# A change to a kernel

A Trainium2 kernel in Tile. Each change is traced through the code before it is run; then its result is given, and at the end why.

## The inputs

From the reference program:

~~~python
D_MODEL = 1024
BATCH = 1
SEQ = 256
DEPTH = 2
N_META = 16
CHUNK = 64
PAD_FRONT = (-N_META) % CHUNK
BRANCH_WIDTH = 512
N_BRANCH = 4
D_FF = 4 * D_MODEL
NORM_EPS = 1e-6
RET_HEADS = 4
RET_DK = 64
RET_DV = 128
RET_ROPE_BASE = 10000.0
S5_GROUP = 16
S5_GROUPS = BRANCH_WIDTH // S5_GROUP
S5_STATE = 64
SSD_HEADDIM = 64
SSD_HEADS = BRANCH_WIDTH // SSD_HEADDIM
SSD_GROUPS = 2
SSD_STATE = 128
SSD_CONV = 4
SSD_CONV_DIM = BRANCH_WIDTH + 2 * SSD_GROUPS * SSD_STATE
HG_HEADS = 4
HG_DK = BRANCH_WIDTH // HG_HEADS
HG_DV = BRANCH_WIDTH // HG_HEADS
IN_SIZES = (RET_HEADS * RET_DK, RET_HEADS * RET_DK, RET_HEADS * RET_DV, RET_HEADS * RET_DV,
            BRANCH_WIDTH,
            BRANCH_WIDTH, SSD_CONV_DIM, SSD_HEADS,
            HG_HEADS * HG_DK, HG_HEADS * HG_DK, HG_HEADS * HG_DV, HG_HEADS * HG_DV,
            N_BRANCH * D_MODEL)
IN_DIM = sum(IN_SIZES)
kernel_name = 'hybrid_ret_s5_ssd_hgrn2_trunk'
_first_inputs = setup_inputs
~~~

The reference program's inputs, by name, type and shape:

~~~text
x: float32 [1, 256, 1024]
meta_tokens: float32 [16, 1024]
w_in: float32 [2, 1024, 9736]
w_branch: float32 [2, 4, 512, 1024]
w_out: float32 [2, 1024, 1024]
norm_pre_mix: float32 [2, 1024]
norm_post_mix: float32 [2, 1024]
norm_pre_mlp: float32 [2, 1024]
norm_post_mlp: float32 [2, 1024]
w_up: float32 [2, 1024, 4096]
w_down: float32 [2, 4096, 1024]
ret_gn_w: float32 [2, 512]
s5_lam_re: float32 [2, 32, 64]
s5_lam_im: float32 [2, 32, 64]
s5_b_re: float32 [2, 32, 64, 16]
s5_b_im: float32 [2, 32, 64, 16]
s5_c_re: float32 [2, 32, 16, 64]
s5_c_im: float32 [2, 32, 16, 64]
s5_d: float32 [2, 512]
s5_log_step: float32 [2, 32]
s5_glu_w: float32 [2, 512, 1024]
s5_glu_b: float32 [2, 1024]
ssd_conv_w: float32 [2, 4, 1024]
ssd_conv_b: float32 [2, 1024]
ssd_dt_bias: float32 [2, 8]
ssd_a_log: float32 [2, 8]
ssd_d: float32 [2, 8]
ssd_norm_w: float32 [2, 512]
hgrn_lb: float32 [2, 512]
hgrn_norm_w: float32 [2, 512]
~~~

## The kernel

This version passes the check below. Parts that the changes do not touch are left out, as marked.

~~~python
from contextlib import ExitStack, nullcontext
import numpy as np
import concourse.bass as bass
import concourse.tile as tile
from concourse import mybir
from concourse._compat import with_exitstack
F32 = mybir.dt.float32
F32R = mybir.dt.float32r
I32 = mybir.dt.int32
AF = mybir.ActivationFunctionType
ALU = mybir.AluOpType
PSUM = bass.MemoryType.PSUM
D = 1024
DEPTH = 2
NMETA = 16
T = 272
NX = 256
EPS = 1e-6
CH = 64
O_RQ, O_RK, O_RV, O_RG = 0, 256, 512, 1024
O_S5, O_SZ, O_XBC, O_DT = 1536, 2048, 2560, 3584
O_HQ, O_HF, O_HI, O_HG = 3592, 4104, 4616, 5128
O_GATE = 5640
B_S5, B_HG, B_SSD, B_RET = 1, 3, 2, 0
def chunk_order():
    order = []
    for l in range(DEPTH):
        def win(off, n):
            return [("in", l, off + 128 * i) for i in range(n)]
        def gates(n):
            return win(O_GATE + n * D, 8)
        def branch(n):
            return [("br", l, n, m) for m in range(0, 8, 2)]
        order += win(O_HF, 4) + win(O_HQ, 4) + win(O_HI, 4) + win(O_XBC, 8) + win(O_S5, 4) + win(O_HG, 4)
        order += gates(B_HG) + win(O_SZ, 4) + branch(B_HG) + gates(B_SSD)
        order += win(O_RQ, 2) + win(O_RK, 2) + win(O_RV, 4) + branch(B_SSD) + win(O_RG, 4) + gates(B_RET)
        order += gates(B_S5) + [("glu", l, i) for i in range(4)] + branch(B_RET) + branch(B_S5)
        order += [("out", l, m) for m in range(8)]
        order += [("up", l, m) for m in range(32)]
        order += [("dn", l, m, c) for m in range(8) for c in range(4)]
    return order
ORDER = chunk_order()
GRP = 1
PARAMS = {}
# ... lines 45 to 50 left out
NPAR = _n
CONSTS = {}
# ... lines 53 to 57 left out
NCONST = _n
SSDC = {"inde": (0, 384), "indo": (384, 384), "rm": (768, 272), "rst": (1040, 272)}
NSSDC = 1312
NST, NHI, NLO = 3, 3, 2
PD, PS = 1500, 400
HN, FP = 3000, 3000
RES_DVE, RES_END = 6, 6
RES_PE = ("mb", "mb", "mc")
STORE = ((3, 5), (6, 8), (5, 6))
HOLD = 2
OK = 4
HL, EH = (2, 3), (3, 4)
AK, WARM = 5, 14
LH, LO, LU = (2,), (2,), (2,)
ENG = mybir.EngineType
LEVELS = (0, 1, 2, 4, 8, 16, 32)
def shape_constants():
    f = np.float32
    p = np.arange(128)
    c = np.zeros((128, NCONST), f)
    def put(name, a):
        o, w = CONSTS[name]
        c[:, o:o + w] = a
# ... lines 81 to 128 left out
def layout(inp):
# ... lines 130 to 158 left out
    def put(l, name, v):
        o, n = PARAMS[name]
        par[l, :, o:o + n] = v
    def cols(v):
        return v.reshape(-1, 128).T
    for l in range(DEPTH):
# ... lines 165 to 175 left out
        put(l, "s5d", np.tile(a["s5_d"][l].reshape(16, 32), (1, 4)).T)
        put(l, "lb0", cols(a["hgrn_lb"][0]))
        put(l, "lb1", cols(a["hgrn_lb"][1]))
    bc = np.zeros((DEPTH, 2, 64, 4, 4, 4, 2, 16), np.float32)
    for i, nm in enumerate(("s5_b_re", "s5_b_im", "s5_c_re", "s5_c_im")):
        v = a[nm].reshape(DEPTH, 4, 4, 2, *a[nm].shape[2:])
        v = v.transpose(0, 3, 4, 1, 2, 5) if i < 2 else v.transpose(0, 3, 5, 1, 2, 4)
# ... lines 183 to 192 left out
EXP_C = (1.9875691500e-4, 1.3981999507e-3, 8.3334519073e-3, 4.1665795894e-2, 1.6666665459e-1, 5.0000001201e-1)
MAGIC = 12582912.0
PIO2 = (1.5703125, 4.83751296997e-4, 7.54978995489e-8)
SIN_C = (-1.9515295891e-4, 8.3321608736e-3, -1.6666654611e-1)
COS_C = (2.443315711809948e-5, -1.388731625493765e-3, 4.166664568298827e-2)
GELU_A, GELU_B = 0.7978845608028654, 0.044715
class Net:
    def __init__(self, ctx, tc, io, dbg=None):
        self.tc, self.nc, self.io, self.dbg = tc, tc.nc, io, dbg or {}
        nc = self.nc
        pool = lambda n, b=1, **k: ctx.enter_context(tc.tile_pool(name=n, bufs=b, **k))
        self.cp = pool("cp")
        self.wp = pool("wp")
        self.xp = pool("xp")
        self.tp = pool("tp")
        self.sp = pool("sp")
        self.pg = pool("pg", 3, space=PSUM)
        self.pm = pool("pm", 2, space=PSUM)
        self.uid = 0
        self.h = self.cp.tile([128, 8, T], F32, name="h")
        self.cst = self.cp.tile([128, NCONST], F32, name="cst")
        self.par = self.cp.tile([128, DEPTH, NPAR], F32, name="par")
        self.lvl = self.cp.tile([128, len(LEVELS), 128], mybir.dt.uint8, name="lvl")
        hv = io["h"].rearrange("p (k t) -> p k t", k=8)
        with tc.high_priority(offset=30000):
            nc.sync.dma_start(out=self.par, in_=io["par"])
        with tc.high_priority(offset=10000):
            for k in range(0, 8, 2):
                nc.sync.dma_start(out=self.h[:, k:k + 2], in_=hv[:, k:k + 2])
        self.wi = 0
        self.wq = []
        self.hold = {}
    def slot(self, k, shape, dt=F32):
        self.uid += 1
        return self.tp.tile(shape, dt, tag=f"S{k}", bufs=1, name=f"S{k}_{self.uid}")
    def s5t(self, tag):
        self.uid += 1
        return self.xp.tile([128, 1088], F32, tag=tag, bufs=1, name=f"{tag}_{self.uid}")
    def load_after(self, out, in_, dep):
        self.nc.gpsimd.tensor_copy(out[(slice(None),) + (slice(0, 1),) * (len(out.shape) - 1)],
                                   dep[(slice(None),) + (slice(0, 1),) * (len(out.shape) - 1)])
        self.nc.scalar.dma_start(out=out, in_=in_)
    def t1(self, shape, dt=F32, tag="T1", bufs=6):
        self.uid += 1
        return self.sp.tile(shape, dt, tag=tag, bufs=bufs, name=f"{tag}_{self.uid}")
    def bank(self, tag="ma"):
        self.uid += 1
        return self.pm.tile([128, 512], F32, tag=tag, bufs={"ma": 2, "mb": 2, "mc": 1}[tag], name=f"{tag}_{self.uid}")
    def gbank(self):
        self.uid += 1
        return self.pg.tile([128, 512], F32, tag="g", name=f"g_{self.uid}")
    def c(self, name):
        o, w = CONSTS[name]
        return self.cst[:, o:o + w]
    def p(self, l, name, i=None):
        o, w = PARAMS[name]
        return self.par[:, l, o:o + w] if i is None else self.par[:, l, o + i:o + i + 1]
    def dump(self, name, ap):
        if name in self.dbg:
            self.nc.sync.dma_start(out=self.dbg[name], in_=ap)
    def behind(self, *key):
        return self.tc.issue_after(self.hold[key].ins) if key in self.hold else nullcontext()
    def chunk(self, *want):
        nc = self.nc
        assert ORDER[self.wi] == want, (ORDER[self.wi], want)
        if not self.wq:
            with self.tc.high_priority(offset=PD if self.wi else 20000):
                g = self.wi // GRP
                if g == 6:
                    lv = self.slot(7, [128, len(LEVELS), 128], I32)
                    nc.sync.dma_start(out=lv, in_=self.io["lvl"].rearrange("p (l s) -> p l s", l=len(LEVELS)))
                    nc.gpsimd.tensor_copy(self.lvl, lv)
                st = self.wp.tile([128, 1024], F32, tag="wst", bufs=NST, name=f"wst{g}")
                nc.sync.dma_start(out=st, in_=self.io["w"][g])
                self.wq = [st]
        st = self.wq.pop(0)
        with self.tc.high_priority(offset=PS):
            hi = self.wp.tile([128, 1024], F32R, tag="whi", bufs=NHI, name=f"whi{self.wi}")
            lo = self.wp.tile([128, 1024], F32R, tag="wlo", bufs=NLO, name=f"wlo{self.wi}")
            with self.behind(self.wi, 0):
                a = nc.scalar.activation(hi, st, AF.Copy)
            with self.behind(self.wi, 1):
                nc.vector.tensor_tensor(out=lo, in0=st, in1=hi.bitcast(F32), op=ALU.subtract)
            if self.wi == 0:
                self.begin = a
        self.wi += 1
        return hi, lo
    def gemm(self, out, w, wk, x, xk, n, start=True, stop=True, after=None, late=False):
        hi, lo = w
        at = x if callable(x) else lambda k: (x[0][:, k, x[2]], x[1][:, k, x[2]])
        for k in range(n):
            a = hi[:, (wk + k) * 128:(wk + k + 1) * 128]
            b = lo[:, (wk + k) * 128:(wk + k + 1) * 128]
            r, s = at(xk + k)
            st, en = start and k == 0, stop and k == n - 1
            with self.tc.issue_after(after[1].ins) if after and k == after[0] else nullcontext():
                self.nc.tensor.matmul(out, lhsT=a, rhs=r, start=st, stop=False)
            self.nc.tensor.matmul(out, lhsT=a, rhs=s, start=False, stop=False)
            if not late:
                end = self.nc.tensor.matmul(out, lhsT=b, rhs=r, start=False, stop=en)
        if late:
            for k in range(n):
                end = self.nc.tensor.matmul(out, lhsT=lo[:, (wk + k) * 128:(wk + k + 1) * 128], rhs=at(xk + k)[0],
                                            start=False, stop=stop and k == n - 1)
        return end
    def proj(self, l, off, x, n=T, late=False, after=None):
        ps = self.gbank()[:, :n]
        self.gemm(ps, self.chunk("in", l, off), 0, x, 0, 8, late=late, after=after)
        return ps
    def split(self, src, hi, lo, scale=1.0):
        nc = self.nc
        nc.scalar.activation(hi, src, AF.Copy, scale=scale)
        if scale == 1.0:
            nc.vector.tensor_tensor(out=lo, in0=src, in1=hi.bitcast(F32), op=ALU.subtract)
        else:
            nc.vector.scalar_tensor_tensor(out=lo, in0=src, scalar=scale, in1=hi.bitcast(F32), op0=ALU.mult,
                                           op1=ALU.subtract)
    def rsqrt(self, ps, n, r, eps=True, table=None):
        a = self.nc.scalar.activation(r, ps, AF.Ln, scale=1.0 / n, bias=self.eps if eps else 0.0)
        if table:
            with self.tc.issue_after(a.ins):
                self.tables(table)
        self.act = self.nc.scalar.activation(r, r, AF.Exp, scale=-0.5)
    def tables(self, name):
        self.tc.keep_in_program_order(self.nc.scalar.preload_act_table_set(name))
    def xhl(self, l, nm):
        return (self.xp.tile([128, 8, T], F32R, tag="xh", name=f"xh_{nm}{l}"),
                self.xp.tile([128, 8, T], F32R, tag="xl", name=f"xl_{nm}{l}"))
    def run(self):
        nc = self.nc
        self.eps = self.cp.tile([128, 1], F32, name="eps")
        nc.vector.memset(self.eps, EPS)
        nc.scalar.preload_act_table_set("natural_log")
        self.kpad = [self.cp.tile([128, 2, 384], F32, name=f"kpad{i}") for i in range(2)]
        self.onesr = self.cp.tile([128, 128], F32R, name="onesr")
        self.vpad = [self.cp.tile([128, 512], F32, name=f"vpad{i}") for i in range(2)]
# ... lines 329 to 332 left out
        z, ps = self.kpad[0][:, 0, T:384], self.bank("mc")[0:384 - T, 0:384 - T]
        for _ in range(WARM):
            nc.tensor.matmul(ps, lhsT=z, rhs=z, start=True, stop=True)
        for l in range(DEPTH):
            self.layer(l)
    def layer(self, l):
        nc = self.nc
        last = l == DEPTH - 1
        t0 = NMETA if last else 0
        N = T - t0
        full, sl = slice(0, T), slice(t0, T)
        h = self.h
        if l == 0:
            with self.tc.high_priority(offset=1440):
                nc.sync.dma_start(out=self.cst, in_=self.io["cst"])
            self.pre = self.pre_tiles(0, "npre", full, False)
            with self.tc.high_priority(offset=3000):
                for k in range(8):
                    for f in self.pre[2]:
                        f(k)
            self.hold.update({(2, 0): self.sq, (1, 1): self.add, (2, 1): self.add})
        nh, nl, _, ps = self.pre
        ps = ps()
        xh, xl = self.xhl(l, "u")
        r = self.t1([128, T], tag="rs", bufs=2)
        with self.tc.high_priority(offset=3000):
            self.rsqrt(ps, D, r, table="exp_and_others" if l == 0 else None)
            if l:
                self.tables("exp_and_others")
            if EH[l]:
                self.hold[self.wi + EH[l], 0] = self.act
        def norm():
            for k in range(8):
                u = self.t1([128, T], tag="sq", bufs=3)
                nc.vector.scalar_tensor_tensor(out=u, in0=h[:, k], scalar=self.p(l, "npre", k), in1=r, op0=ALU.mult,
                                               op1=ALU.mult)
                self.split(u, xh[:, k], xl[:, k])
        u_raw = lambda k: (nh(k), nl(k))
        u_all, u_sl = (xh, xl, full), (xh, xl, sl)
        hg = self.hgrn_in(l, u_raw, r, norm, t0)
        if l == 0:
            self.scalars()
        yhg = self.hgrn(l, hg)
        ysd = self.ssd(l, self.ssd_in(l, u_all))
        if l == 0:
            self.s5_params()
        s5y = self.s5(l, self.s5_in(l, u_all))
        g = self.gate_silu(l, O_HG, u_sl, N, 5)
        yhg = self.finish(l, "hg", yhg, self.hf(l, "hgn"), g, sl)
        G = self.gates(l, B_HG, u_sl, N, (3, 4))
        z = self.gate_silu(l, O_SZ, u_sl, N, 1)
        self.acc = self.xp.tile([128, 8, T], F32, tag="big", name=f"acc{l}")
        self.merge(l, B_HG, yhg, G, sl, True)
        ysd = self.ssd_fin(l, ysd, z, sl)
        if not last:
            idle, self.ahead = self.s5_prep(l + 1, 0)
        G = self.gates(l, B_SSD, u_sl, N, (10, 12))
        rt = self.ret_in(l, u_all, t0)
        self.merge(l, B_SSD, ysd, G, sl, False)
        yr = self.ret(l, rt)
        yr = self.finish(l, "ret", yr, self.hf(l, "gnw"), self.gate_silu(l, O_RG, u_sl, N, 5), sl)
        G = self.gates(l, B_RET, u_sl, N, (3, 4))
        G5 = self.gates(l, B_S5, u_sl, N, (10, 12))
        s5y = self.glu(l, s5y, (8, 2), sl)
        self.merge(l, B_RET, yr, G, sl, False)
        self.merge(l, B_S5, s5y, G5, sl, False)
        mh, ml = self.xhl(l, "m")
        for k in range(8):
            self.split(self.acc[:, k, sl], mh[:, k, sl], ml[:, k, sl], scale=0.5)
        first = []
        def project(m, ps):
            first.append(self.gemm(ps, self.chunk("out", l, m), 0, (mh, ml, sl), 0, 8,
                                   after=(OK, first[0]) if m == 1 else None, late=m in LO))
        mw, ps = self.sums_of(l, "npost", N, project)
        nh, nl, fs, ps2 = self.pre_tiles(l, "npm", sl, True)
        self.residual(mw, ps, sl, fs)
        if not last:
            self.fill(idle[0])
        ps = ps2()
        e4, e2 = (self.t1([128, T], tag=t, bufs=b)[:, :N] for t, b in (("e4", 1), ("tmp", 4)))
# ... lines 413 to 415 left out
        for m in range(32):
            ps = self.gbank()[:, :N]
            self.gemm(ps, self.chunk("up", l, m), 0, lambda k: (nh(k), nl(k)), 0, 8, late=m in LU)
            if m % 4 == 0:
                i = m // 2
                hid.append(tuple(self.slot(k, [128, 4, T], F32R) if k < 15 else
                                 self.xp.tile([128, 4, T], F32R, tag="yh", name=f"hid{l}") for k in (i, i + 1)))
# ... lines 423 to 425 left out
            nc.gpsimd.tensor_tensor(out=q, in0=a, in1=a, op=ALU.mult)
            self.split(q, hid[-1][0][:, m % 4, :N], hid[-1][1][:, m % 4, :N])
        def down(m, ps):
            for c in range(4):
                w = self.chunk("dn", l, m, c)
                for i in range(2):
                    a, b = hid[2 * c + i]
                    self.gemm(ps, w, 4 * i, (a, b, slice(0, N)), 0, 4, start=(c == 0 and i == 0),
                              stop=(c == 3 and i == 1))
        dw, ps = self.sums_of(l, "npom", N, down, e4)
        if last:
            fs = None
        else:
            self.pre = self.pre_tiles(l + 1, "npre", full, False)
            fs = self.pre[2]
        self.residual(dw, ps, sl, fs, eps=False)
        if not last:
            self.fill(idle[1])
    def pre_tiles(self, l, wname, sl, big):
# ... lines 445 to 452 left out
        acc, last, seen = self.t1([128, T], tag="ssq", bufs=2)[:, :n], {}, []
        def hi(k):
            nc.scalar.activation(nh(k), self.h[:, k, sl], AF.Copy, scale=self.p(l, wname, k))
        def sq(k):
            last["q"] = q = self.t1([128, T], tag="sq", bufs=3)[:, :n] if seen else acc
            self.sq = nc.scalar.activation(q, self.h[:, k, sl], AF.Square)
            if 0 < len(seen) < 7:
                e = nc.gpsimd if l or big else nc.vector
                self.add = e.tensor_tensor(out=acc, in0=acc, in1=q, op=ALU.add)
            seen.append(k)
        def lo(k):
            nc.vector.scalar_tensor_tensor(out=nl(k), in0=self.h[:, k, sl], scalar=self.p(l, wname, k),
                                           in1=nh(k).bitcast(F32), op0=ALU.mult, op1=ALU.subtract)
        def sums():
            ps = self.bank("ma")[:, :n]
            with self.tc.high_priority(offset=3000):
                nc.tensor.matmul(ps, lhsT=self.c("ones"), rhs=acc, start=True, stop=False)
                self.ones = nc.tensor.matmul(ps, lhsT=self.c("ones"), rhs=last["q"], start=False, stop=True)
            return ps
        return nh, nl, (hi, sq, lo), sums
    def sums_of(self, l, wname, N, mm, extra=None):
        nc = self.nc
        big = self.xp.tile([128, 8, T], F32, tag="big", name=f"big_{wname}{l}")
# ... lines 476 to 495 left out
    def fill(self, f):
        with self.tc.high_priority(offset=FP):
            f(self.tc.issue_after(self.ones.ins), self.tc.issue_after(self.act.ins))
    def residual(self, mw, ps, sl, fs, eps=True):
        nc = self.nc
        r = self.t1([128, T], tag="rs", bufs=2)[:, :sl.stop - sl.start]
        out = self.io["out"].rearrange("p (k t) -> p k t", k=8)
        def mul(e, k):
            e.tensor_tensor(out=mw[:, k], in0=mw[:, k], in1=r, op=ALU.mult)
        def add(e, k):
            e.tensor_tensor(out=self.h[:, k, sl], in0=self.h[:, k, sl], in1=mw[:, k], op=ALU.add)
# ... lines 507 to 542 left out
    def store(self, out, mw, sl, m, n):
        d = self.nc.sync.dma_start(out=out[:, 0:m], in_=mw[:, 0:m])
        for a, b in STORE:
            with self.tc.issue_after(d.ins):
                d = self.nc.sync.dma_start(out=out[:, a:b], in_=self.h[:, a:b, sl])
    def gates(self, l, n, u, N, gs):
        G = [self.slot(k, [128, 4, T]) for k in gs]
        for m in range(8):
            ps = self.proj(l, O_GATE + n * D + m * 128, u, N)
            self.nc.scalar.activation(G[m // 4][:, m % 4, :N], ps, AF.Tanh, scale=0.5)
        return G
    def merge(self, l, n, y, G, sl, first):
        nc = self.nc
        N = sl.stop - sl.start
        for m in range(8):
            g = G[m // 4][:, m % 4, :N]
            if m % 2 == 0:
                w = self.chunk("br", l, n, m)
            ps = self.gbank()[:, :N]
            self.gemm(ps, w, 4 * (m % 2), (y[0], y[1], sl), 0, 4)
            a = self.acc[:, m, sl]
            if first:
                nc.vector.scalar_tensor_tensor(out=a, in0=g, scalar=1.0, in1=ps, op0=ALU.add, op1=ALU.mult)
            else:
                t = self.t1([128, T], tag="tmp", bufs=4)[:, :N]
                nc.vector.scalar_tensor_tensor(out=t, in0=g, scalar=1.0, in1=ps, op0=ALU.add, op1=ALU.mult)
                nc.gpsimd.tensor_tensor(out=a, in0=a, in1=t, op=ALU.add)
    def gate_silu(self, l, off, u, N, k):
        nc = self.nc
        g = self.slot(k, [128, 4, T])[:, :, :N]
        for i in range(4):
            ps = self.proj(l, off + 128 * i, u, N)
            nc.scalar.activation(g[:, i], ps, AF.Tanh, scale=0.5)
            nc.vector.scalar_tensor_tensor(out=g[:, i], in0=g[:, i], scalar=1.0, in1=ps, op0=ALU.add, op1=ALU.mult)
        return g
    def ypair(self, l, nm):
        return (self.xp.tile([128, 4, T], F32R, tag="yh", bufs=1, name=f"yh_{nm}{l}"),
                self.xp.tile([128, 4, T], F32R, tag="yl", bufs=1, name=f"yl_{nm}{l}"))
    def turn(self, out, x, rhs=None):
        if rhs is None:
            self.nc.tensor.transpose(out, x, self.c("ident"))
        else:
            self.nc.tensor.matmul(out, lhsT=x, rhs=rhs, start=True, stop=True)
    def tokens(self, fm, rhs, dst01, dst2, tag="ma"):
        nc = self.nc
        ps = self.bank(tag).rearrange("p (s e) -> p s e", s=4)
        for s in range(2):
            self.turn(ps[:, s], fm[:, 128 * s:128 * s + 128], rhs)
        self.turn(ps[0:16, 2], fm[:, 256:272], rhs)
        nc.scalar.activation(dst01, ps[:, 0:2], AF.Copy)
        nc.scalar.activation(dst2, ps[0:16, 2], AF.Copy)
    def scores(self, *many, rows=128):
        nc = self.nc
        for s, (c0, q0) in enumerate(((0, 0), (272, 128), (416, 256))):
            for ps, k, q, base in many:
                b = slice(base, base + rows)
                nc.tensor.matmul(ps[:, c0:c0 + T - q0], lhsT=k[b, 128 * s:128 * s + 128], rhs=q[b, q0:T], start=True,
                                 stop=True)
    def attend(self, *many):
        nc = self.nc
        for s, (t, p0) in enumerate(((0, 0), (128, 272), (256, 416))):
            for out, v01, v2, P in many:
                nc.tensor.matmul(out[:, t:T], lhsT=v01[s] if s < 2 else v2, rhs=P[:, p0:p0 + T - t], start=s == 0,
                                 stop=s == 2)
    def total(self, ps, x):
        hi, lo = (self.t1([128, T], F32R, tag=t, bufs=b) for t, b in (("tmp", 4), ("sq", 3)))
        self.split(x, hi, lo)
        self.nc.tensor.matmul(ps, lhsT=self.onesr, rhs=hi, start=True, stop=False)
        self.nc.tensor.matmul(ps, lhsT=self.onesr, rhs=lo, start=False, stop=True)
    def headnorms(self, y, sq, r):
        nc = self.nc
        for hd in range(4):
            ps = self.bank()[:, :T]
            self.total(ps, sq[hd])
            a = nc.scalar.activation(r[:, hd], ps, AF.Copy)
        self.rsqrts([r[:, 0:2], r[:, 2:4]], 128, a)
        nc.vector.tensor_tensor(out=y, in0=y, in1=r, op=ALU.mult)
    def rsqrts(self, rs, n, after):
        sc = self.nc.scalar
        with self.tc.high_priority(offset=HN):
            for name, f, kw in (("natural_log", AF.Ln, dict(scale=1.0 / n, bias=self.eps)),
                                ("exp_and_others", AF.Exp, dict(scale=-0.5))):
                with self.tc.issue_after(after.ins):
                    t = sc.preload_act_table_set(name)
                with self.tc.issue_after(t.ins):
                    for r in rs:
                        after = sc.activation(r, r, f, **kw)
    def finish(self, l, nm, y, w, gate, sl):
        nc = self.nc
        yh, yl = self.ypair(l, nm)
        for i in range(4):
            yi = y[:, i, sl]
            nc.vector.scalar_tensor_tensor(out=yi, in0=yi, scalar=w[:, i:i + 1], in1=gate[:, i], op0=ALU.mult,
                                           op1=ALU.mult)
            self.split(yi, yh[:, i, sl], yl[:, i, sl])
        self.dump(f"y_{nm}h_{l}", yh.bitcast(F32))
        self.dump(f"y_{nm}l_{l}", yl.bitcast(F32))
        return yh, yl
    def hf(self, l, name):
        o, w = PARAMS[name]
        o -= PARAMS["gnw"][0]
        return self.half[:, l, o:o + w]
    def scalars(self):
# ... lines 646 to 649 left out
        self.half = self.cp.tile([128, DEPTH, n], F32, name="half")
        v.tensor_scalar(out=self.half, in0=self.par[:, :, o:o + n], scalar1=0.5, scalar2=None, op0=ALU.mult)
        e = self.cp.tile([128, 24], F32, name="lbt")
# ... lines 653 to 667 left out
        self.stp = self.cp.tile([128, DEPTH, 17], F32, name="stp")
        o = PARAMS["ls"][0]
        self.exp_acc(self.stp, self.par[:, :, o:o + 17], [DEPTH, 17])
    def exp_acc(self, out, src, shape):
# ... lines 672 to 674 left out
        w = self.sp.tile([128, 5, 34], F32, tag="ex", bufs=1, name=f"ex{self.uid}")
# ... lines 676 to 690 left out
    def s5_params(self):
        nc = self.nc
        v, g = nc.vector, nc.gpsimd
        DD = [128, DEPTH, 16]
# ... lines 695 to 699 left out
        def tt(o, a, b, op):
            g.tensor_tensor(out=o, in0=a, in1=b, op=op)
        def ts(o, a, s1, op0, s2=None, op1=None):
            if op1 is None:
                g.tensor_scalar(out=o, in0=a, scalar1=s1, scalar2=None, op0=op0)
            else:
                g.tensor_scalar(out=o, in0=a, scalar1=s1, scalar2=s2, op0=op0, op1=op1)
# ... lines 707 to 712 left out
        k, r, z, sn, cs = new(), new(), new(), new(), new()
# ... lines 714 to 757 left out
        pw = self.cp.tile([128, 2, 5, DEPTH, 16], F32, name="s5p")
# ... lines 759 to 762 left out
        def cmul(oR, oI, aR, aI, bR, bI):
            tt(oR, aR, bR, ALU.mult)
            tt(d, aI, bI, ALU.mult)
            tt(oR, oR, d, ALU.subtract)
            tt(oI, aR, bI, ALU.mult)
            tt(d, aI, bR, ALU.mult)
            tt(oI, oI, d, ALU.add)
        P = lambda i: (pw[:, 0, i], pw[:, 1, i])
# ... lines 771 to 775 left out
        c5 = self.cp.tile([128, 2, 4, DEPTH, 16], F32, name="s5c")
# ... lines 777 to 797 left out
        self.eb = self.cp.tile([128, 2, DEPTH, 16, 8], F32, name="s5eb")
        self.ea = self.cp.tile([128, 2, DEPTH, 16, 9], F32, name="s5ea")
# ... lines 800 to 824 left out
        m4 = self.cp.tile([128, DEPTH, 16], F32, name="s5m")
# ... lines 826 to 828 left out
    def s5_table(self, l, b, slot):
# ... lines 830 to 832 left out
        E = [slot[:, 288 * i:288 * i + 288].rearrange("p (q a b) -> p q a b", q=4, a=9) for i in range(2)]
        tm = slot[:, 576:864].rearrange("p (q a b) -> p q a b", q=4, a=9)
        A = [self.ea[:, r, l, pr].unsqueeze(3).to_broadcast(sh) for r in range(2)]
        B = [self.eb[:, r, l, pr].unsqueeze(2).to_broadcast(sh) for r in range(2)]
# ... lines 837 to 843 left out
    def s5_prep(self, l, b, after=None):
        nc = self.nc
        v, g = nc.vector, nc.gpsimd
        pr = slice(4 * b, 4 * b + 4)
        raw = self.s5t("s5a")
        with self.tc.issue_after(after.ins) if after else nullcontext():
            nc.scalar.dma_start(out=raw[:, 0:512], in_=self.io["bc"][l][:, 512 * b:512 * b + 512])
        R4 = raw[:, 0:512].rearrange("p (a q x) -> p a q x", a=4, q=4)
        def outer(e, f, x, out, tmp, r):
            n = f.shape[2]
            sh = [128, 4, n, 32]
            F = [f[:, i, :, l, pr].rearrange("p n q -> p q n").unsqueeze(3).to_broadcast(sh) for i in range(2)]
            X = [x[:, i].unsqueeze(2).to_broadcast(sh) for i in range(2)]
            e.tensor_tensor(out=out, in0=X[r], in1=F[0], op=ALU.mult)
            e.tensor_tensor(out=tmp, in0=X[1 - r], in1=F[1], op=ALU.mult)
            e.tensor_tensor(out=out, in0=out, in1=tmp, op=ALU.add if r else ALU.subtract)
        view = lambda a: a.rearrange("p (q n x) -> p q n x", q=4, n=4)
        bs = self.s5t("s5g")[:, 0:1024].rearrange("p (r q n x) -> p r q n x", r=2, q=4, n=4)
        for r in range(2):
            outer(v, self.c5, R4[:, 0:2], bs[:, r], view(raw[:, 512:1024]), r)
        slot = [self.s5t(t) for t in ("s5b", "s5c", "s5d")]
        tab = self.s5t("s5e")
        tab2 = slot[2][:, 0:512]
        E = self.s5_table(l, b, tab)
        cx = [c[:, 0:640].rearrange("p (q n x) -> p q n x", q=4, n=5) for c in slot[:2]]
        outer(v, self.pw[:, :, 1:5], R4[:, 2:4], cx[0][:, :, 1:5], view(raw[:, 512:1024]), 0)
        outer(g, self.pw[:, :, 1:5], R4[:, 2:4], cx[1][:, :, 1:5], view(tab2), 1)
        for r in range(2):
            nc.scalar.activation(cx[r][:, :, 0], R4[:, 2 + r], AF.Copy)
        st = slot[2][:, 512:1064].rearrange("p (r q c) -> p r q c", r=2, q=4)
        z = [slot[i][:, o:o + 272].rearrange("p (q c) -> p q c", q=4) for i, o in ((0, 640), (1, 768))]
        ki = slot[2][:, 0:512].rearrange("p (q s x) -> p q s x", q=4, s=4)
        bi = self.s5t("s5f")[:, 0:1024].rearrange("p (r q x) -> p r q x", r=2, q=4)
        nb = slot[1][:, 640:768].rearrange("p (q x) -> p q x", q=4)
        nc.scalar.activation(nb, bs[:, 1, :, 3], AF.Copy, scale=-1.0)
        def kd(pe=nullcontext(), act=nullcontext()):
            kp = self.bank("mc")[0:32].rearrange("p (q d x) -> p q d x", q=4, d=4)
            with pe:
                for q in range(4):
                    nc.tensor.matmul(kp[:, q], lhsT=bs[:, 0, q, 3], rhs=cx[0][:, q, 0:4], start=True, stop=False)
                    nc.tensor.matmul(kp[:, q], lhsT=nb[:, q], rhs=cx[1][:, q, 0:4], start=False, stop=True)
            for s in range(1, 4):
                g.memset(ki[32 * s:32 * s + 32, :, 0:s], 0.0)
            with act:
                for s in range(4):
                    nc.scalar.activation(ki[32 * s:32 * s + 32, :, s:4], kp[:, :, 0:4 - s], AF.Copy)
        def bt(pe=nullcontext(), act=nullcontext()):
            tp = [self.bank("mb").rearrange("p (q x) -> p q x", q=4) for r in range(2)]
            with pe:
                for r in range(2):
                    for q in range(4):
                        self.turn(tp[r][:, q], bs[:, r, q].rearrange("p s x -> p (s x)"))
            with act:
                for r in range(2):
                    nc.scalar.activation(bi[:, r], tp[r], AF.Copy)
        return (kd, bt), (bi, ki, cx, E, st, z)
    def s5_in(self, l, u):
        nc = self.nc
        uf = self.early[:, 0:4].rearrange("p a (c s) -> p a c s", s=4)
        for i in range(4):
            ps = self.proj(l, O_S5 + 128 * i, u)
            nc.scalar.activation(uf[:, i], ps.rearrange("p (c s) -> p c s", s=4), AF.Copy)
        W = self.slot(9, [128, 4, 4, 68])
        for q in range(4):
            for s in range(4):
                o, i = W[32 * s:32 * s + 32, :, q, :], uf[32 * q:32 * q + 32, :, :, s]
                if q % 2:
                    nc.vector.tensor_copy(o, i)
                else:
                    nc.scalar.activation(o, i, AF.Copy)
        return W.rearrange("p a q c -> p (a q) c")
    def s5(self, l, W):
        nc = self.nc
        yf = self.slot(6, [128, 2, 68, 4])
        for b in range(4):
            Y = self.cmy[:, 2:4].rearrange("p a (q c) -> p (a q) c", q=4)
            if l and b == 0:
                prep = self.ahead
            else:
                fs, prep = self.s5_prep(l, b, self.decay if l and b == 1 else self.begin)
                for f in fs:
                    f()
            self.s5_run(l, b, W, prep, Y[:, 4 * (b % 2):4 * (b % 2) + 4])
            if b == 1:
                for i, ps in enumerate(self.s5_out(Y)):
                    nc.scalar.activation(yf[:, i], ps, AF.Copy)
        gh, gl = self.slot(9, [128, 4, T], F32R), self.slot(7, [128, 4, T], F32R)
        cs = lambda a: a.rearrange("p (c s) -> p c s", s=4)
        for i in range(2):
            self.split(yf[:, i], cs(gh[:, i]), cs(gl[:, i]))
        for i, ps in enumerate(self.s5_out(Y)):
            self.split(ps, cs(gh[:, 2 + i]), cs(gl[:, 2 + i]))
        return gh, gl
    def s5_run(self, l, b, W, prep, Y):
        nc = self.nc
        v, g = nc.vector, nc.gpsimd
        bi, ki, cx, E, st, z = prep
        pr = slice(4 * b, 4 * b + 4)
        V = []
        for r in range(2):
            vp = self.bank("mb")[:, :T].rearrange("p (q c) -> p q c", q=4)
            for q in range(4):
                nc.tensor.matmul(vp[:, q], lhsT=bi[:, r, q], rhs=W[:, 4 * b + q], start=True, stop=True)
            V.append(vp)
        eR, eI = E
        ta = self.slot(7, [128, 4, 4, 68])
        a1, a2, a3, a4 = (ta[:, i] for i in range(4))
        v.tensor_tensor(out=a1, in0=V[0], in1=eR, op=ALU.mult)
        v.tensor_tensor(out=a2, in0=V[1], in1=eI, op=ALU.mult)
        v.tensor_tensor(out=a3, in0=V[1], in1=eR, op=ALU.mult)
        v.tensor_tensor(out=a4, in0=V[0], in1=eI, op=ALU.mult)
        g.tensor_tensor(out=a1, in0=a1, in1=a2, op=ALU.add)
        v.tensor_tensor(out=a3, in0=a3, in1=a4, op=ALU.subtract)
        m4 = a2
        g.tensor_scalar(out=m4, in0=self.m4[:, l, pr].unsqueeze(2).to_broadcast([128, 4, 68]), scalar1=1.0, scalar2=None,
                        op0=ALU.mult)
        g.memset(m4[:, :, 0:1], 0.0)
        fl = lambda a: a.rearrange("p q c -> p (q c)")
        for zz, aa in zip(z, (a1, a3)):
            v.tensor_tensor_scan(out=fl(zz), data0=fl(m4), data1=fl(aa), initial=0.0, op0=ALU.mult, op1=ALU.add)
        g.memset(st[:, :, :, 0:1], 0.0)
        sR, sI = st[:, 0, :, 1:69], st[:, 1, :, 1:69]
        g.tensor_tensor(out=a1, in0=z[0], in1=eR, op=ALU.mult)
        v.tensor_tensor(out=a2, in0=z[1], in1=eI, op=ALU.mult)
        v.tensor_tensor(out=sR, in0=a1, in1=a2, op=ALU.subtract)
        g.tensor_tensor(out=a3, in0=z[0], in1=eI, op=ALU.mult)
        v.tensor_tensor(out=a4, in0=z[1], in1=eR, op=ALU.mult)
        v.scalar_tensor_tensor(out=sI, in0=a3, scalar=-1.0, in1=a4, op0=ALU.mult, op1=ALU.subtract)
        du = a1
        g.tensor_tensor(out=du, in0=W[:, pr], in1=self.p(l, "s5d")[:, pr].unsqueeze(2).to_broadcast([128, 4, 68]),
                        op=ALU.mult)
        yp = self.bank("mb")[:, :T].rearrange("p (q c) -> p q c", q=4)
        for q in range(4):
            nc.tensor.matmul(yp[:, q], lhsT=ki[:, q].rearrange("p s x -> p (s x)"), rhs=W[:, 4 * b + q],
                             start=True, stop=False)
            for r in range(2):
                nc.tensor.matmul(yp[:, q], lhsT=cx[r][:, q, 1:5].rearrange("p s x -> p (s x)"),
                                 rhs=st[:, r, q, 0:68], start=False, stop=(r == 1))
        v.tensor_tensor(out=Y, in0=yp, in1=du, op=ALU.add)
    def s5_out(self, Y):
        nc = self.nc
        Y = Y.rearrange("p q c -> p (q c)")
        nc.scalar.activation(Y, Y, AF.Gelu_apprx_tanh)
        G = Y.rearrange("p (a q c) -> p a q c", a=2, q=4)
        out = []
        for a in range(2):
            ps = self.bank("mb")[:, :T].rearrange("p (s c) -> p s c", s=4)
            for s in range(4):
                for q in range(4):
                    nc.tensor.matmul(ps[32 * q:32 * q + 32, s], lhsT=self.c("ident")[:, 32 * s:32 * s + 32],
                                     rhs=G[:, a, q], start=True, stop=True)
            out.append(ps.rearrange("p s c -> p c s"))
        return out
    def glu(self, l, x, ks, sl):
        nc = self.nc
        N = sl.stop - sl.start
        yh, yl = (self.slot(k, [128, 4, T], F32R) for k in ks)
        t = self.slot(6, [128, 4, T])[:, :, :N]
        hb = self.hf(l, "glub")
        for m in range(4):
            w = self.chunk("glu", l, m)
            pa, pb = self.gbank()[:, :N], self.gbank()[:, :N]
            self.gemm(pa, w, 0, (*x, sl), 0, 4)
            self.gemm(pb, w, 4, (*x, sl), 0, 4)
            a, th = t[:, 2 * (m % 2)], t[:, 2 * (m % 2) + 1]
            nc.scalar.activation(a, pa, AF.Identity, scale=0.5, bias=hb[:, m:m + 1])
            nc.scalar.activation(th, pb, AF.Tanh, scale=0.5, bias=hb[:, 4 + m:5 + m])
            nc.vector.scalar_tensor_tensor(out=a, in0=th, scalar=1.0, in1=a, op0=ALU.add, op1=ALU.mult)
            self.split(a, yh[:, m, sl], yl[:, m, sl])
        self.dump(f"y_s5h_{l}", yh.bitcast(F32))
        self.dump(f"y_s5l_{l}", yl.bitcast(F32))
        return yh, yl
    def hgrn_in(self, l, raw, r, norm, t0):
        nc = self.nc
        v, g = nc.vector, nc.gpsimd
        F = self.slot(0, [128, 4, T])
        kgs, qs, qgs = (self.slot(k, [128, 4, T]) for k in (1, 2, 3))
        KG, Q, QG = ([a[:, 0:2], a[:, 2:4]] for a in (kgs, qs, qgs))
        y = self.slot(8, [128, 4, T])
        for i in range(4):
            second = l == 0 and i == 1
            ps = self.proj(l, O_HF + 128 * i, raw, late=i in LH or second, after=(AK, self.ones) if second else None)
            f = F[:, i]
# ... lines 1027 to 1051 left out
    def hgrn(self, l, hg):
# ... lines 1053 to 1058 left out
        slot, at = self.slot(5, [128, 1088]), 0
# ... lines 1060 to 1068 left out
        PP = [self.slot(6 + hp, [128, 2, 432]) for hp in range(2)]
# ... lines 1070 to 1151 left out
    def ssd_in(self, l, u):
        nc = self.nc
        v, g = nc.vector, nc.gpsimd
        self.early = self.xp.tile([128, 8, T], F32, tag="big", name=f"early{l}")
        wd = self.sp.tile([128, 8, 8], F32, tag="wd", bufs=1, name=f"wd{l}")
        with self.tc.issue_after(self.begin.ins):
            nc.scalar.dma_start(out=wd, in_=self.io["wdt"][l].rearrange("p (k h) -> p k h", k=8))
        wdh = self.wp.tile([128, 1024], F32R, tag="whi", bufs=NHI, name=f"wdh{l}")
        wdl = self.wp.tile([128, 1024], F32R, tag="wlo", bufs=NLO, name=f"wdl{l}")
# ... lines 1161 to 1164 left out
        ps = self.gbank()[:, :T]
        self.gemm(ps, (wdh, wdl), 0, u, 0, 8)
        dtb = self.p(l, "dtb")
        s1 = self.xp.tile([128, 4, T], F32, tag="yh", name=f"dts{l}")
# ... lines 1169 to 1171 left out
        nc.scalar.activation(ab, ps, AF.Abs, bias=dtb)
        nc.scalar.activation(dt, ps, AF.Relu, bias=dtb)
# ... lines 1174 to 1179 left out
        sca, slot = self.slot(9, [128, 2, 384]), self.xp.tile([128, 1088], F32, tag="yl", name=f"dtc{l}")
# ... lines 1181 to 1188 left out
        LR = self.slot(12, [128, 1088], F32R)
        L = [LR[:, 384 * i:384 * i + 384] for i in range(2)]
        R = LR[:, 768:768 + T]
# ... lines 1192 to 1202 left out
        dk = self.sp.tile([128, 3, 8], F32, tag="dk", bufs=1, name=f"dk{l}")
        tp = self.bank("mb").rearrange("p (s h r) -> p s h r", s=4, h=8)
# ... lines 1205 to 1211 left out
        self.cmy = self.slot(11, [128, 4, T])
# ... lines 1213 to 1236 left out
    def ssd(self, l, sd):
        nc = self.nc
        v, g = nc.vector, nc.gpsimd
        L, R, xs, bm, cm, v01, v2 = sd
        yt = self.slot(0, [128, 4, T])
        sm = self.early[:, 4:8].rearrange("p a t -> p (a t)")[:, 0:864].rearrange("p (g c) -> p g c", g=2)
        for gr in range(2):
            ps = self.bank("mb")[:, :432]
            self.scores((ps, bm[:, gr], cm[:, gr], 0))
            v.tensor_tensor(out=sm[:, gr], in0=ps, in1=self.c("m432"), op=ALU.mult)
        for gr in range(2):
            mts = (2 * gr, 2 * gr + 1)
            EE = [self.slot(13 + mt % 2, [128, 2, 432]) for mt in mts]
            for hh in range(2):
                sg = [self.bank("mb")[:, :432] for _ in mts]
                self.scores(*[(p, L[hh], R, 32 * mt) for p, mt in zip(sg, mts)], rows=32)
                for p, ee in zip(sg, EE):
                    E = ee[:, hh]
                    nc.scalar.activation(E, p, AF.Relu, scale=-1.0)
                    self.decay = nc.scalar.activation(E, E, AF.Exp, scale=-1.0)
                    g.tensor_tensor(out=E, in0=E, in1=sm[:, gr], op=ALU.mult)
            for ee, mt in zip(EE, mts):
                yp = self.bank("mb")[:, :T]
                self.attend(*[(yp[64 * hh:64 * hh + 64], [v01[:, s, 2 * mt + hh] for s in range(2)], v2[:, 2 * mt + hh],
                               ee[:, hh]) for hh in range(2)])
                v.scalar_tensor_tensor(out=yt[:, mt], in0=xs[:, mt], scalar=self.hf(l, "sd")[:, mt:mt + 1], in1=yp,
                                       op0=ALU.mult, op1=ALU.add)
        return yt
    def ssd_fin(self, l, yt, z, sl):
        nc = self.nc
        v, g = nc.vector, nc.gpsimd
        yh, yl = self.ypair(l, "ssd")
        N = sl.stop - sl.start
        r, sq = (self.slot(k, [128, 4, T])[:, :, :N] for k in (13, 14))
        for gr in range(2):
            for tl in range(2):
                mt = 2 * gr + tl
                y = yt[:, mt, sl]
                v.tensor_tensor(out=y, in0=y, in1=z[:, mt], op=ALU.mult)
                nc.scalar.activation(sq[:, mt], y, AF.Square)
            g.tensor_tensor(out=sq[:, 2 * gr], in0=sq[:, 2 * gr], in1=sq[:, 2 * gr + 1], op=ALU.add)
            ps = self.bank("ma")[:, :N]
            nc.tensor.matmul(ps, lhsT=self.c("ones"), rhs=sq[:, 2 * gr], start=True, stop=True)
            a = nc.scalar.activation(r[:, gr], ps, AF.Copy)
        self.rsqrts([r[:, 0], r[:, 1]], 256, a)
        for mt in range(4):
            y = yt[:, mt, sl]
            v.scalar_tensor_tensor(out=y, in0=y, scalar=self.p(l, "ssdn", mt), in1=r[:, mt // 2], op0=ALU.mult,
                                   op1=ALU.mult)
            self.split(y, yh[:, mt, sl], yl[:, mt, sl])
        self.dump(f"y_ssdh_{l}", yh.bitcast(F32))
        self.dump(f"y_ssdl_{l}", yl.bitcast(F32))
        return yh, yl
    def ret_in(self, l, u, t0):
        nc = self.nc
        g = nc.gpsimd
        qk = self.slot(1, [128, 4, T])
        if t0:
            g.memset(qk[:, 0:2, 0:t0], 0.0)
        for i in range(4):
            a = t0 if i < 2 else 0
            ps = self.proj(l, (O_RQ, O_RQ + 128, O_RK, O_RK + 128)[i], (u[0], u[1], slice(a, T)), T - a)
            nc.scalar.activation(qk[:, i, a:T], ps, AF.Copy)
        rot = [self.slot(k, [128, 4, T]) for k in (8, 2)]
        for i in range(2):
            self.load_after(rot[i], self.io["rot"].rearrange("p (c k t) -> p c k t", c=2, k=4)[:, i], qk[:, 0:1, 0:1])
        sw = self.slot(13, [128, 4, T])
        qf, k = self.slot(14, [128, 4, T]), self.kpad[1]
        q = qf[:, 0:2]
        for i in range(4):
            ps = self.bank()[:, :T]
            nc.tensor.matmul(ps, lhsT=self.c("swap"), rhs=qk[:, i], start=True, stop=True)
            nc.vector.tensor_tensor(out=sw[:, i], in0=ps, in1=rot[1][:, i], op=ALU.mult)
            g.tensor_tensor(out=qk[:, i], in0=qk[:, i], in1=rot[0][:, i], op=ALU.mult)
            g.tensor_tensor(out=q[:, i] if i < 2 else k[:, i - 2, 0:T], in0=qk[:, i], in1=sw[:, i], op=ALU.add)
        v01, v2 = self.slot(0, [128, 2, 4, 128]), self.vpad[0].rearrange("p (i e) -> p i e", i=4)
        for i in range(4):
            ps = self.proj(l, O_RV + 128 * i, u)
            fm = qf[:, 2 + i % 2]
            nc.scalar.activation(fm, ps, AF.Copy)
            self.tokens(fm, self.c("cen"), v01[:, :, i], v2[0:16, i])
        return q, k, v01, v2
    def ret(self, l, rt):
        nc = self.nc
        q, k, v01, v2 = rt
        y = self.slot(13, [128, 4, T])
        PP = [self.slot(k, [128, 2, 432]) for k in (8, 2)]
        sq, r = self.slot(11, [128, 4, T]), self.slot(1, [128, 4, T])
        for pair in range(2):
            ps = [self.bank()[:, :432] for _ in range(2)]
            self.scores(*[(p, k[:, pair], q[:, pair], 64 * i) for i, p in enumerate(ps)], rows=64)
            for i, p in enumerate(ps):
                nc.vector.tensor_tensor(out=PP[pair][:, i], in0=p, in1=self.c("m432"), op=ALU.mult)
            for i in range(2):
                hd = 2 * pair + i
                yp = self.bank("mb")[:, :T]
                self.attend((yp, [v01[:, s, hd] for s in range(2)], v2[:, hd], PP[pair][:, i]))
                nc.scalar.activation(sq[:, hd], yp, AF.Square)
                nc.scalar.activation(y[:, hd], yp, AF.Copy)
        self.headnorms(y, [sq[:, hd] for hd in range(4)], r)
        return y
@with_exitstack
def trunk(ctx, tc, io, dbg=None):
    Net(ctx, tc, io, dbg).run()
def kernel(**inputs):
    import concourse.bacc as _bacc
    from concourse.bass_utils import run_bass_kernel_spmd as _run
    nc = _bacc.Bacc("TRN2", target_bir_lowering=False, num_devices=1)
    arrays = {f"in_{k}": v for k, v in layout(inputs).items()}
    io = {k[3:]: nc.dram_tensor(k, v.shape, mybir.dt.from_np(v.dtype), kind="ExternalInput").ap()
          for k, v in arrays.items()}
    io["out"] = nc.dram_tensor("out_0", (128, 8 * NX), F32, kind="ExternalOutput").ap()
    with tile.TileContext(nc, schedule_with_timeline_sim=True) as tc:
        trunk(tc, io)
    r = _run(nc, [arrays], core_ids=[0])
# ... lines 1352 to 1354 left out
~~~

## The check

Each version is built for the chip and then run in the instruction-level simulator with its race detector on. The run must end, and the outputs must be finite and agree with the reference within bounds. A version can fail by a data race, a semaphore race, a deadlock, NaN or inf, wrong values, a read of memory that it has not written, or a refusal by the build. The simulator fills memory that was never written with NaN and refuses most reads of bytes that still belong to an earlier tile. Tile gives a tile its slot at its first write; tiles of one tag take their slots in the order in which the code first writes them, while other ready work may be reordered; a deadlock over slots is found when the kernel is built.

## Change 1, to the kernel above

~~~diff
--- before.py
+++ after.py
@@ -68,6 +68,7 @@
 OK = 4
 HL, EH = (2, 3), (3, 4)
 AK, WARM = 5, 14
+S5_AT = (0, 3, 5, 8), 10
 LH, LO, LU = (2,), (2,), (2,)
 ENG = mybir.EngineType
 LEVELS = (0, 1, 2, 4, 8, 16, 32)
@@ -222,6 +223,8 @@
         self.wi = 0
         self.wq = []
         self.hold = {}
+        self.stages = []
+        self.last = None
     def slot(self, k, shape, dt=F32):
         self.uid += 1
         return self.tp.tile(shape, dt, tag=f"S{k}", bufs=1, name=f"S{k}_{self.uid}")
@@ -255,6 +258,8 @@
     def chunk(self, *want):
         nc = self.nc
         assert ORDER[self.wi] == want, (ORDER[self.wi], want)
+        while self.stages and self.stages[0][0] <= self.wi:
+            self.stages.pop(0)[1]()
         if not self.wq:
             with self.tc.high_priority(offset=PD if self.wi else 20000):
                 g = self.wi // GRP
@@ -294,6 +299,7 @@
             for k in range(n):
                 end = self.nc.tensor.matmul(out, lhsT=lo[:, (wk + k) * 128:(wk + k + 1) * 128], rhs=at(xk + k)[0],
                                             start=False, stop=stop and k == n - 1)
+        self.last = end
         return end
     def proj(self, l, off, x, n=T, late=False, after=None):
         ps = self.gbank()[:, :n]
@@ -376,7 +382,7 @@
         ysd = self.ssd(l, self.ssd_in(l, u_all))
         if l == 0:
             self.s5_params()
-        s5y = self.s5(l, self.s5_in(l, u_all))
+        self.s5(l, self.s5_in(l, u_all))
         g = self.gate_silu(l, O_HG, u_sl, N, 5)
         yhg = self.finish(l, "hg", yhg, self.hf(l, "hgn"), g, sl)
         G = self.gates(l, B_HG, u_sl, N, (3, 4))
@@ -384,8 +390,6 @@
         self.acc = self.xp.tile([128, 8, T], F32, tag="big", name=f"acc{l}")
         self.merge(l, B_HG, yhg, G, sl, True)
         ysd = self.ssd_fin(l, ysd, z, sl)
-        if not last:
-            idle, self.ahead = self.s5_prep(l + 1, 0)
         G = self.gates(l, B_SSD, u_sl, N, (10, 12))
         rt = self.ret_in(l, u_all, t0)
         self.merge(l, B_SSD, ysd, G, sl, False)
@@ -393,7 +397,10 @@
         yr = self.finish(l, "ret", yr, self.hf(l, "gnw"), self.gate_silu(l, O_RG, u_sl, N, 5), sl)
         G = self.gates(l, B_RET, u_sl, N, (3, 4))
         G5 = self.gates(l, B_S5, u_sl, N, (10, 12))
-        s5y = self.glu(l, s5y, (8, 2), sl)
+        assert not self.stages
+        s5y = self.glu(l, self.s5_end(), (8, 2), sl)
+        if not last:
+            idle, self.ahead = self.s5_prep(l + 1, 0)
         self.merge(l, B_RET, yr, G, sl, False)
         self.merge(l, B_S5, s5y, G5, sl, False)
         mh, ml = self.xhl(l, "m")
@@ -915,25 +922,36 @@
     def s5(self, l, W):
         nc = self.nc
         yf = self.slot(6, [128, 2, 68, 4])
-        for b in range(4):
-            Y = self.cmy[:, 2:4].rearrange("p a (q c) -> p (a q) c", q=4)
+        Y = self.cmy[:, 2:4].rearrange("p a (q c) -> p (a q) c", q=4)
+        now = {}
+        def prep(b):
             if l and b == 0:
-                prep = self.ahead
+                now["fs"], now["prep"] = (), self.ahead
             else:
-                fs, prep = self.s5_prep(l, b, self.decay if l and b == 1 else self.begin)
-                for f in fs:
-                    f()
-            self.s5_run(l, b, W, prep, Y[:, 4 * (b % 2):4 * (b % 2) + 4])
+                now["fs"], now["prep"] = self.s5_prep(l, b, self.decay if l and b == 1 else self.begin)
+        def products(b):
+            for f in now["fs"]:
+                f(self.tc.issue_after(self.last.ins))
+        def states(b):
+            now["run"] = self.s5_run(l, b, W, now["prep"], Y[:, 4 * (b % 2):4 * (b % 2) + 4])
+            next(now["run"])
+        def outputs(b):
+            next(now["run"])
             if b == 1:
                 for i, ps in enumerate(self.s5_out(Y)):
                     nc.scalar.activation(yf[:, i], ps, AF.Copy)
-        gh, gl = self.slot(9, [128, 4, T], F32R), self.slot(7, [128, 4, T], F32R)
-        cs = lambda a: a.rearrange("p (c s) -> p c s", s=4)
-        for i in range(2):
-            self.split(yf[:, i], cs(gh[:, i]), cs(gl[:, i]))
-        for i, ps in enumerate(self.s5_out(Y)):
-            self.split(ps, cs(gh[:, 2 + i]), cs(gl[:, 2 + i]))
-        return gh, gl
+        def end():
+            gh, gl = self.slot(9, [128, 4, T], F32R), self.slot(7, [128, 4, T], F32R)
+            cs = lambda a: a.rearrange("p (c s) -> p c s", s=4)
+            for i in range(2):
+                self.split(yf[:, i], cs(gh[:, i]), cs(gl[:, i]))
+            for i, ps in enumerate(self.s5_out(Y)):
+                self.split(ps, cs(gh[:, 2 + i]), cs(gl[:, 2 + i]))
+            return gh, gl
+        self.s5_end = end
+        for b in range(4):
+            for at, f in zip(S5_AT[0], (prep, products, states, outputs)):
+                self.stages.append((self.wi + b * S5_AT[1] + at, lambda f=f, b=b: f(b)))
     def s5_run(self, l, b, W, prep, Y):
         nc = self.nc
         v, g = nc.vector, nc.gpsimd
@@ -943,7 +961,8 @@
         for r in range(2):
             vp = self.bank("mb")[:, :T].rearrange("p (q c) -> p q c", q=4)
             for q in range(4):
-                nc.tensor.matmul(vp[:, q], lhsT=bi[:, r, q], rhs=W[:, 4 * b + q], start=True, stop=True)
+                with self.tc.issue_after(self.last.ins):
+                    nc.tensor.matmul(vp[:, q], lhsT=bi[:, r, q], rhs=W[:, 4 * b + q], start=True, stop=True)
             V.append(vp)
         eR, eI = E
         ta = self.slot(7, [128, 4, 4, 68])
@@ -972,14 +991,17 @@
         du = a1
         g.tensor_tensor(out=du, in0=W[:, pr], in1=self.p(l, "s5d")[:, pr].unsqueeze(2).to_broadcast([128, 4, 68]),
                         op=ALU.mult)
+        yield
         yp = self.bank("mb")[:, :T].rearrange("p (q c) -> p q c", q=4)
         for q in range(4):
-            nc.tensor.matmul(yp[:, q], lhsT=ki[:, q].rearrange("p s x -> p (s x)"), rhs=W[:, 4 * b + q],
-                             start=True, stop=False)
+            with self.tc.issue_after(self.last.ins):
+                nc.tensor.matmul(yp[:, q], lhsT=ki[:, q].rearrange("p s x -> p (s x)"), rhs=W[:, 4 * b + q],
+                                 start=True, stop=False)
             for r in range(2):
                 nc.tensor.matmul(yp[:, q], lhsT=cx[r][:, q, 1:5].rearrange("p s x -> p (s x)"),
                                  rhs=st[:, r, q, 0:68], start=False, stop=(r == 1))
         v.tensor_tensor(out=Y, in0=yp, in1=du, op=ALU.add)
+        yield
     def s5_out(self, Y):
         nc = self.nc
         Y = Y.rearrange("p q c -> p (q c)")
@@ -1321,7 +1343,7 @@
         q, k, v01, v2 = rt
         y = self.slot(13, [128, 4, T])
         PP = [self.slot(k, [128, 2, 432]) for k in (8, 2)]
-        sq, r = self.slot(11, [128, 4, T]), self.slot(1, [128, 4, T])
+        sq, r = self.slot(4, [128, 4, T]), self.slot(1, [128, 4, T])
         for pair in range(2):
             ps = [self.bank()[:, :432] for _ in range(2)]
             self.scores(*[(p, k[:, pair], q[:, pair], 64 * i) for i, p in enumerate(ps)], rows=64)
~~~

### Trace

1. Hunks in order.
 - `S5_AT = (0, 3, 5, 8), 10`: new constant.
 - `__init__`: adds `self.stages` and `self.last`.
 - `chunk`: runs due stages before it loads a weight.
 - `gemm`: stores its final matmul in `self.last`.
 - `layer`: `s5` no longer returns a value; `s5_prep(l + 1, 0)` moves from after `ssd_fin` to after `glu`; `self.s5_end()` supplies `glu`'s input.
 - `s5`: becomes a list of stages over S6, S7, S9, S11, tags `s5a` to `s5g`, and banks `mb`, `mc`.
 - `s5_run`: becomes a generator with two yields, plus `issue_after` edges on some matmuls.
 - `ret`: `sq` moves from S11 to S4.

2. Stage indices. In `ORDER`, relative to the layer, HF, HQ, HI, XBC and S5 fill 0 to 23. HG is 24–27, gates HG 28–35, SZ 36–39, br HG 40–43, gates SSD 44–51, RQ and RK 52–55, RV 56–59, br SSD 60–63, RG 64–67, gates RET 68–75, gates S5 76–83, glu 84–87. The argument `self.s5_in(l, u_all)` is evaluated first, so `self.wi` is 24 on entry to `s5`. The stages fall at 24, 27, 29, 32 for b=0; 34, 37, 39, 42 for b=1; 44, 47, 49, 52 for b=2; 54, 57, 59, 62 for b=3. They are sorted, and every index is visited once by a `chunk` call. The list is therefore empty after 62, and `assert not self.stages` at 84 holds. Layer 1 begins at 168 with an empty list.

3. Python mechanics. `lambda f=f, b=b: f(b)` binds at definition, and `pop(0)[1]()` passes no arguments. No stage calls `chunk` or `gemm`, so there is no recursion. `states(b)` advances the generator to the first `yield` and `outputs(b)` to the second; both exist, so there is no StopIteration. No `with` spans a yield. For l=1, b=0, `now["fs"]` is `()`, and the product loop runs zero times. `kd` and `bt` take `pe` first, and each gets its own `issue_after` object. `self.last` is set by gemms long before index 27.

4. Can an `issue_after` edge close a cycle? At a stage inside `chunk`, `self.last` is the end of the preceding gemm, because the current gemm starts after `chunk` returns. Each edge therefore leads to an earlier-traced PE instruction. Remaining cycles would need a tile whose accessors are traced after the first write of the next tile of its tag; the following steps look for one.

5. S9, `W`. Written in `s5_in`, last read in `outputs(3)` at 62 by `rhs=W[:, 4 * b + q]`. The window's other slots are 5 (HG), 3 and 4, 1 (SZ), 13 and 14 (`ssd_fin`), 10 and 12, then 1, 8, 2, 13, 14, 0 (`ret_in`), 13, 8, 2, 4, 1 (`ret`), 5, 3, 4, 10, 12. None is 9. The next S9 tile is `gh` in `end`, called at 84.

6. S7, `ta`. One tile per b, first written in `states(b)`; its last reader is `v.tensor_tensor(out=Y, in0=yp, in1=du, ...)` in `outputs(b)`. `states(1)` is at 39 and `outputs(0)` at 32. Trips 2 and 3 are 49 after 42, and 59 after 52. `gl` takes S7 at 84, after 62. The `lvl` staging tile in S7 is only at g == 6. The order holds.

7. S6, `yf`. `tile()` is called at 24, but the slot comes at the first write, at 42 in `outputs(1)`. The earlier printed S6 holder is `PP` in `hgrn`, traced before. `end` reads `yf`, and only afterwards does `glu` write `t = self.slot(6, ...)`, since `self.s5_end()` is evaluated as an argument before the body.

8. S11, `cmy`. `Y` is half of `cmy`, now alive until `end` runs `s5_out(Y)` at 84. Would a second S11 tile in `ret` (traced at 64) have been a trap? It would wait for a release that depends on later accessors; the diff moves exactly that tile: `sq, r = self.slot(4, ...), self.slot(1, ...)`. No other printed S11 request lies between `cmy` and the `up` loop. Within `Y`, b=2 overwrites what b=0 left only after `outputs(1)` has traced its Gelu and the matmuls reading it, so Tile orders that as write-after-read.

9. S4 for `sq`. The previous S4 tile is G of branch HG, last read in `merge` at 40–43. `ret` traces after `merge(l, B_SSD, ...)`. The next S4 tile is `gates(l, B_RET, ...)`, first written after `headnorms` has read `sq[hd]`. Shape is `[128, 4, T]` on both sides, so nothing grows.

10. Tags `s5a`–`s5g`, one buffer each. `prep(b+1)` at 34, 44, 54 follows `outputs(b)` at 32, 42, 52, which holds the last reads of `ki`, `cx` and `st`. The moved `s5_prep(l + 1, 0)` comes after 84. At its old place, index 44, it would have interleaved with b=2; the move avoids that. `fill(idle[0])` and `fill(idle[1])` still follow the assignment of `idle`, and `self.ahead` is read in layer 1 at relative 24 onward. There `prep(1)` at 34 follows `outputs(0)` at 32.

11. PSUM. The pools hold `g` 3, `ma` 2, `mb` 2, `mc` 1, all 8 banks as before. In a stage `kp` takes `mc`, `bt` two `mb`, `states` two `mb`, `outputs` one and then two in turn. Does any `mb` tile stay open across a yield? `V` is last read by a1 to a4 before the first yield, and `yp` is created after it. The surrounding `proj` or `merge` uses only `g`, which no stage takes; `ma` users in `tokens` and `ssd_fin` do not call `chunk` while a bank is open. So each reuse waits on earlier-traced readers.

12. Accumulation in `yp`. Each q runs start, then two accumulations, in disjoint columns of one bank. The Trainium skill's PSUM page says a `first_mm` clears the bits of the whole bank on the quadrants written, so q+1's start must come after q's last accumulation. Trace order per q is unchanged, and Tile keeps queue order for TensorE pairs on one bank; the new edge points only to an older gemm and reverses nothing. `kp` and `vp` keep their order as well.

13. Other shared state: `early` (tag `big`) is read by `s5_in` into `W` before `acc` is first written at 40, and no stage touches it. `yh`/`yl` tags and `t1` tags are not used by stages. `gh` and `gl` now go straight into `glu`, whose outputs are S8 and S2, free since `ret`'s `PP` was read by `attend`.

14. ScalarE functions. Gelu now falls at 42 and 84, among Tanh gates and near the `rsqrts` table preloads. The Trainium skill states that the compiler back end puts a table load before each activation that needs one, so placement changes cost, not values. The operands of every activation are as before.

15. Partly hidden bodies (`hgrn`, `ssd_in`, `sums_of`) are not shown in full; `yhg`'s own slot is one. It was read after the whole of `s5` before the change too, so it already coexisted with S6, S7, S9 and S11.

16. Weighing. No fault was met. The riskiest new access is the long-lived `Y` in S11, still read at 84; it is closed by `sq` moving to slot 4. Next is the prepared state for layer 1, closed by tracing `s5_prep(l + 1, 0)` after `self.s5_end()`. The forecast is that the version builds, runs to the end and agrees with the reference.

Verdict before the run: it passes the check (chance of passing: 88 in 100).

### Result

The version passed the check. It also gave the right result on a Trainium2 chip.

## Why change 1 passed

A near version deadlocked:

~~~text
DeadlockException: Deadlock detected!
Tile s5e_221_2801 (needed by I-2802, InstTensorTensor from kernel.py::844) is waiting for a slot of tag 's5e' of pool 'xp' (bufs=1); all of that tag's slots are held by s5e_211_2769.
Tile s5d_220_2800 (needed by I-3027, InstMemset from kernel.py::983) is waiting for a slot of tag 's5d' of pool 'xp' (bufs=1); all of that tag's slots are held by s5d_210_2768.
Tile s5a_241_3210 (needed by I-3211, InstDMACopy from kernel.py::857) is waiting for a slot of tag 's5a' of pool 'xp' (bufs=1); all of that tag's slots are held by s5a_216_2789.
[cut]
~~~

From that version to this one:

~~~diff
--- before.py
+++ after.py
@@ -391,6 +391,4 @@
         self.merge(l, B_HG, yhg, G, sl, True)
         ysd = self.ssd_fin(l, ysd, z, sl)
-        if not last:
-            idle, self.ahead = self.s5_prep(l + 1, 0)
         G = self.gates(l, B_SSD, u_sl, N, (10, 12))
         rt = self.ret_in(l, u_all, t0)
@@ -402,4 +400,6 @@
         assert not self.stages
         s5y = self.glu(l, self.s5_end(), (8, 2), sl)
+        if not last:
+            idle, self.ahead = self.s5_prep(l + 1, 0)
         self.merge(l, B_RET, yr, G, sl, False)
         self.merge(l, B_S5, s5y, G5, sl, False)
~~~

Every `s5_prep` call takes the tags `s5a` to `s5g`, each with `bufs=1`. A tile can leave its slot only after its last reader.

For `self.ahead` those readers are in layer 1's `s5_run`. They need layer 1's `W`, and so the finished output of layer 0. The change spreads layer 0's four blocks over indices 24 to 62. `prep(2)` is due at 44 and `prep(3)` at 54.

The near version kept `idle, self.ahead = self.s5_prep(l + 1, 0)` after `ssd_fin`, at index 44, just before `prep(2)`. The names in its message fit. Counting `uid` from there, the early preparation ends at `s5f_212`, then come two G slots and one gate bank, so `prep(2)` starts at `s5a_216` and owns `s5e_221`.

So `s5e_211`, the early tile, blocks block 2, and its layer 1 readers wait on block 2. The count also makes `s5a_241` block 3's, waiting behind `s5a_216`.

In the passing version the call stands after `self.s5_end()`, when all stages have run, as `assert not self.stages` confirms. In the kernel before the change the old place was safe because `s5` had traced all four blocks first.

The rule comes from the code and the message.

The trace in hindsight. The forecast was right. Step 10 decided it: it places `prep(b+1)` at 34, 44, 54 and the moved call after 84, and sees that the old place falls at 44. Its words "would have interleaved with b=2" stop short of the slots: the early tiles behind `self.ahead` are held until layer 1, so b=2 and b=3 cannot get all of theirs. Step 16 ranked `Y` in S11 above this; what the old S11 request in `ret` would do is not run. Step 15 rested on left-out bodies; the result settles that the hidden parts of `hgrn`, `ssd_in` and `sums_of` do not break this version.

To carry over: when work on single-buffer tags is deferred into later stages, check every other user of those tags that stays put: one prepared ahead for a later layer, whose readers wait on the deferred stages, must be traced after the last deferred stage that first writes those tags, or its held slots deadlock the build.
